# A change to a kernel

A Trainium2 kernel in Tile for eight cores. Each change is traced through the code before it is run; then its result is given, and at the end why.

## The inputs

From the reference program:

~~~python
D_MODEL = 2048
BATCH = 1
SEQ = 512
DEPTH = 2
CHUNK = 64
EPS = 1e-6
NEG = -1e30
CONV_K = 4
HD_A = 128
W_A = D_MODEL // 2
H_A = W_A // HD_A
LOOKBACK = 8
BAND = (LOOKBACK + 1) * CHUNK
REL_MAX = 256
H_B = 4
W_B = D_MODEL // 2
HD_B = W_B // H_B
FORGET_BIAS = 3.0
W_C = D_MODEL // 2
N_BLK_C = 8
BLK_C = W_C // N_BLK_C
C_RG = 8.0
HD_D = 128
W_D = D_MODEL // 2
H_D = W_D // HD_D
EV_SIZES = (W_A, W_A, W_A, W_A, W_B, W_B, W_B, W_B, W_B, 2 * H_B)
OD_SIZES = (W_C, W_C, W_D, W_D, W_D, W_D, H_D, H_D)
EV_IN = sum(EV_SIZES)
OD_IN = sum(OD_SIZES)
W_EV = W_A + W_B
W_OD = W_C + W_D
N_EVEN = (DEPTH + 1) // 2
N_ODD = DEPTH // 2
kernel_name = "hybrid_chunkattn_mlstm_rglru_gdn"
~~~

The reference program's inputs, by name, type and shape, before any split over the cores:

~~~text
x: bfloat16 [1, 512, 2048]
ev_norm: bfloat16 [1, 2048]
ev_w_in: bfloat16 [1, 2048, 9224]
ev_if_bias: bfloat16 [1, 8]
ev_qn_gain: bfloat16 [1, 128]
ev_kn_gain: bfloat16 [1, 128]
ev_rel_bias: bfloat16 [1, 8, 513]
ev_w_out: bfloat16 [1, 2048, 2048]
od_norm: bfloat16 [1, 2048]
od_w_in: bfloat16 [1, 2048, 6160]
od_conv_c_w: bfloat16 [1, 4, 1024]
od_conv_c_b: bfloat16 [1, 1024]
od_gate_w: bfloat16 [1, 8, 128, 256]
od_gate_b: bfloat16 [1, 2048]
od_lambda: bfloat16 [1, 1024]
od_conv_d_w: bfloat16 [1, 4, 3072]
od_a_log: bfloat16 [1, 8]
od_dt_bias: bfloat16 [1, 8]
od_onorm: bfloat16 [1, 128]
od_w_out: bfloat16 [1, 2048, 2048]
~~~

## The kernel

This version passes the check below. Parts that the changes do not touch are left out, as marked.

~~~python
import math
import ml_dtypes
import numpy as np
import concourse.bass as bass
# ... lines 5 to 10 stand in the diff
ALL = ("core_a", "core_b", "hbm")
GROUPS = [list(range(8))]
S = 512
D = 2048
EPS = 1e-6
NEG = -1e30
BLOCKS = [(0, 256), (256, 256)]
# ... lines 18 to 30 left out
def _tables():
    i = np.arange(128)
    s, t = i[:, None], i[None, :]
    tabs = [
        (s == t),
        np.ones((128, 128)),
        (s <= t),
        (s + t == 127),
# ... lines 39 to 54 stand in the diff
    V, A, G, T = nc.vector, nc.scalar, nc.gpsimd, nc.tensor
    out = outs[0]
    x = ins["x"]
    w1 = ins["ev_w_in"]
    w2 = ins["od_w_in"]
# ... lines 60 to 82 stand in the diff
            return PW.tile([128, 512], F32, name="pwt", tag="pwt")
        def ps(dt=F32):
# ... lines 85 to 90 stand in the diff
        tabs = pers("tabs", [128, ntab])
        nc.sync.dma_start(out=tabs[:, 0:256], in_=tabs_d[:, 0:256])
        xt = pers("xt", [128, 4, D])
        xv = x[0].rearrange("(n p) d -> p n d", p=128)
# ... lines 95 to 97 left out
        NV = 41
        vecs = pers("vecs", [NV, 128])
        nc.scalar.dma_start(out=vecs[0:16, :], in_=ins["ev_norm"][0].rearrange("(k p) -> k p", p=128))
        nc.scalar.dma_start(out=vecs[16:18, :], in_=ins["od_norm"][0].rearrange("(k p) -> k p", p=128))
        nc.scalar.dma_start(out=vecs[18:19, :], in_=ins["ev_qn_gain"][:, :])
        nc.scalar.dma_start(out=vecs[19:20, :], in_=ins["ev_kn_gain"][:, :])
        def wload(eng, pid, dst, src, c0, n):
# ... lines 105 to 111 stand in the diff
        wob = pers("wob", [128, 16, 128])
        wzb = pers("wzb", [128, 16, 128])
        h2 = sp // 2
        wload(nc.sync, sp, wq[:], w1, sp * 128, 128)
# ... lines 116 to 135 stand in the diff
        nc.scalar.dma_start(out=vecs[20:24, :], in_=ins["od_conv_c_w"][0])
        nc.scalar.dma_start(out=vecs[24:25, :], in_=ins["od_conv_c_b"][:, :])
        nc.scalar.dma_start(out=vecs[25:26, :], in_=ins["od_gate_b"][0:1, bass.ds(ap_ * 128, 128)])
        nc.scalar.dma_start(out=vecs[26:27, :], in_=ins["od_gate_b"][0:1, bass.ds(ap_ * 128 + 1024, 128)])
        nc.scalar.dma_start(out=vecs[27:28, :], in_=ins["od_lambda"][:, :])
# ... lines 141 to 143 left out
        V.tensor_copy(rel_row[0:1, 513:768], rel_row[0:1, 512:513].to_broadcast([1, 255]))
        nc.scalar.dma_start(out=rel_d[:, :], in_=rel_row[:])
        relq = wk("relq", [128, 512])
        nc.scalar.dma_start(out=relq[:], in_=bass.AP(rel_d, 129, [[1, 128], [1, 512]]))
        xs = pers("xs", [128, 4, 256])
        nc.sync.dma_start(out=xs[:], in_=x[0, :, bass.ds(sp * 256, 256)].rearrange("(n p) c -> p n c", p=128))
# ... lines 150 to 161 stand in the diff
        nc.sync.dma_start(out=wo2[:], in_=ins["od_w_out"][0].rearrange("(k p) c -> p k c", p=128))
        ident = tabs[:, 0:128]
        ones = tabs[:, 128:256]
# ... lines 165 to 173 stand in the diff
        V.tensor_copy(identf[:], ident)
        V.tensor_copy(onesf[:], ones)
        G.tensor_copy(Uf[:], tabs[:, 256:384])
        def const_col(name, val, n=1):
            t = pers(name, [128, n], F32)
            G.memset(t[:], val)
# ... lines 180 to 188 stand in the diff
        G.memset(zrow[:], 0.0)
        pv = ps(BF)
        T.transpose(pv[:, 0:NV], vecs[:], ident[0:NV, 0:NV])
        vc = pers("vc", [128, NV], F32)
# ... lines 193 to 211 stand in the diff
            V.tensor_scalar(v[:, 0:n], ss, inv, EPS, OP.mult, OP.add)
            G.tensor_tensor(r[:, 0:n], v[:, 0:n], c_mhalf[:, 0:n], OP.pow)
            return r
        def bcast_cols(dst_psum, cols, n):
            for i in range(n):
# ... lines 217 to 238 stand in the diff
            T.transpose(ptq[:, j * 128:(j + 1) * 128], relq[:, j * 128:(j + 1) * 128], ident)
        rqT = wk("rqT", [128, 512])
        V.tensor_copy(rqT[:], ptq[:, 0:512])
        pst = pw()
# ... lines 243 to 246 left out
        lam = col(27)
        sl = pers("sl", [128, 4], F32)
        V.scalar_tensor_tensor(sl[:, 0:1], lam, -1.0, lam, OP.mult, OP.max)
        A.activation(sl[:, 1:2], sl[:, 0:1], ACT.Exp, scale=-1.0)
        A.activation(sl[:, 2:3], sl[:, 1:2], ACT.Ln, bias=c_one[:])
        V.tensor_scalar(sl[:, 3:4], lam, -1.0, 0.0, OP.mult, OP.max)
# ... lines 253 to 268 stand in the diff
        kbT = pers("kbT", [128, 2, S])
        lfc = pers("lfc", [128, 4], F32)
        acol = pers("acol", [128, 4], F32)
        fcol = pers("fcol", [128, 4], F32)
        Mbc = pers("Mbc", [128, S], F32)
        x1T = pers("x1T", [128, 2, S])
        hal = pers("hal", [128, 4, S + 3])
# ... lines 276 to 321 stand in the diff
            A.activation(ab[:, 2, :], ab[:, 1, :], ACT.Ln, bias=c_one[:])
            V.scalar_tensor_tensor(lfc[:, i0:i0 + nq], lp, 0.0, ab[:, 2, :], OP.min, OP.subtract)
            pF = ps()
            for i in range(nq):
                ti = i0 + i
                T.matmul(pF[:, i:i + 1], lhsT=Uf[:], rhs=lfc[:, ti:ti + 1], start=True, stop=(ti == 0))
                for j in range(ti):
                    T.matmul(pF[:, i:i + 1], lhsT=onesf[:], rhs=lfc[:, j:j + 1], start=False, stop=(j == ti - 1))
            V.tensor_copy(fcol[:, i0:i0 + nq], pF[:, 0:nq])
            V.tensor_tensor(acol[:, i0:i0 + nq], li, fcol[:, i0:i0 + nq], OP.subtract)
            pa = pw()
            bcast_cols(pa, acol[:, i0:i0 + nq], nq)
            V.tensor_tensor_scan(Mbc[:, sl_], pa[:, 0:nt], zrow[:, 0:nt], 0.0 if b == 0 else Mbc[:, t0 - 1:t0], OP.max, OP.add)
# ... lines 335 to 379 stand in the diff
                    if n > 128:
                        A.activation(Wt[:, 128:n], Mbc[:, t0 + tb + 128:t0 + nt], ACT.Exp, scale=-1.0, bias=acol[:, j:j + 1])
                else:
                    A.activation(Wt[:, 0:n], Mbc[:, t0 + tb:t0 + nt], ACT.Exp, scale=-1.0, bias=acol[:, j:j + 1])
                PT = wk("PT", [128, nt], bufs=4)
                V.scalar_tensor_tensor(PT[:, 0:n], pS[:, 0:n], 1.0 / 16, Wt[:, 0:n], OP.mult, OP.mult)
                PTs.append((tb, PT))
            phT = pw()
# ... lines 388 to 393 left out
            for i in range(nq):
                ti = i0 + i
                pn = pw()
                for j in range(ti + 1):
                    tb, PT = PTs[j]
                    T.matmul(pn[:, 0:129], lhsT=PT[:, i * 128 - tb:(i + 1) * 128 - tb], rhs=vb[:, j, :], start=(j == 0), stop=(j == ti))
                dn = wk("dn", [128, 2], F32)
                A.activation(dn[:, 0:1], pn[:, 128:129], ACT.Abs)
# ... lines 402 to 427 stand in the diff
            letters = "abc"[:len(free)]
            pat = "R p " + " ".join(letters) + " -> S p R " + " ".join(letters)
            with tc.collective(replica_groups=GROUPS, shared_outs=[dst[:]], sems=1) as cc:
                (recv,) = cc.sems
                inc = cc.remote_dma_broadcast_einops(dst[:], src, remote_sem=recv, repeat=pat)
                cc.wait_inc(recv, inc, acquire=[dst[:]])
            return dst
        def mid(b, yall):
            t0, nt = BLOCKS[b]
            nq = nt // 128
            i0 = t0 // 128
            xsend = wk("xsend", [128, 2, nt])
            sqs = []
            for mt in range(2):
# ... lines 442 to 448 left out
                sq = wk("x1sq", [128, nt])
# ... lines 450 to 458 left out
            xall = gather("xall%d" % b, xsend[:], [2, nt])
            sall = gather("sall%d" % b, sss[:], [nq])
            return xall, sall
        def odd(b, xall, sall):
            t0, nt = BLOCKS[b]
            nq = nt // 128
            i0 = t0 // 128
            sl_ = slice(t0, t0 + nt)
            xsrc = lambda k: xall[:, k // 2, k % 2, :]
            ss2 = wk("ss2", [128, 4], F32)
            V.tensor_reduce(ss2[:, 0:nq], sall[:].rearrange("p r q -> p q r"), AX.X, OP.add)
            r2 = rsqrt_cols("r2", ss2[:, 0:nq], nq, 1.0 / D)
            r2h = wk("r2h", [128, 4], F32)
            V.tensor_scalar(r2h[:, 0:nq], r2[:, 0:nq], 0.5, None, OP.mult)
            prb = pw()
            bcast_cols(prb, r2, nq)
            R2 = wk("R2", [128, nt], F32)
            A.copy(R2[:], prb[:, 0:nt])
            def conv(g):
                p = proj(w2f, lambda w, k: w[:, k, g, :], xsrc, t0, nt)
                V.tensor_tensor(hal[:, g, 3 + t0:3 + t0 + nt], p[:, 0:nt], R2[:], OP.mult)
                pc = pw()
                for j in range(4):
# ... lines 482 to 516 stand in the diff
            dc = wk("dc", [128, 6, nq], F32)
            V.tensor_copy(dc[:, 0:2, :], pd[:, 0:2 * nq].rearrange("p (a q) -> p a q", a=2))
            dec, dl = dc[:, 0, :], dc[:, 1, :]
            V.tensor_scalar(dc[:, 2, :], dec, -1.0, None, OP.mult)
            V.tensor_tensor(dc[:, 3, :], dl, dec, OP.subtract)
# ... lines 522 to 528 stand in the diff
            m1 = wk("m1", [128, nt], F32)
            m2 = wk("m2", [128, nt], F32)
            for i in range(nq):
                cs = slice(i * 128, (i + 1) * 128)
                V.tensor_tensor(m1[:, cs], pdb[:, cs], m_incl, OP.add)
                V.scalar_tensor_tensor(m2[:, cs], pdb[:, cs], -1.0, m_str, OP.mult, OP.add)
# ... lines 535 to 538 left out
            for i in range(nq):
                cs = slice(i * 128, (i + 1) * 128)
                A.activation(gT[:, cs], m1[:, cs], ACT.Exp, bias=dc[:, 2, i:i + 1])
                A.activation(gm[:, cs], m2[:, cs], ACT.Exp, bias=dc[:, 0, i:i + 1])
            def l2(src, bias, name):
                sq = wk("l2sq", [128, nt])
                G.tensor_tensor(sq[:], src[:], src[:], OP.mult)
# ... lines 546 to 558 stand in the diff
            for i in range(nq):
                T.transpose(pk[:, i * 128:(i + 1) * 128], kT[:, i * 128:(i + 1) * 128], ident)
            kb = wk("kb", [128, nt])
            kd = wk("kd", [128, nt])
            for i in range(nq):
                cs = slice(i * 128, (i + 1) * 128)
                A.activation(kb[:, cs], pk[:, cs], ACT.Copy, scale=beta[:, 2, i:i + 1])
                A.activation(kd[:, cs], pk[:, cs], ACT.Copy, scale=dc[:, 3, i:i + 1])
            pv_ = ps(BF)
            for i in range(nq):
                T.transpose(pv_[:, i * 128:(i + 1) * 128], v2[:, i * 128:(i + 1) * 128], ident)
# ... lines 570 to 576 stand in the diff
                cs = slice(i * 128, (i + 1) * 128)
                T.matmul(pG[:, cs], lhsT=kT[:, cs], rhs=kT[:, cs], start=True, stop=True)
            for i in range(nq):
                cs = slice(i * 128, (i + 1) * 128)
                T.matmul(pH[:, cs], lhsT=kT[:, cs], rhs=qT[:, cs], start=True, stop=True)
            Am = wk("Am", [128, nt])
# ... lines 583 to 587 left out
            pA = ps(BF)
            for i in range(nq):
                cs = slice(i * 128, (i + 1) * 128)
                T.transpose(pA[:, cs], Am[:, cs], ident)
            AT = wk("AT", [128, nt])
# ... lines 593 to 611 stand in the diff
                    T.matmul(pY[:, cs], lhsT=B[:, cs], rhs=Tm[:, cs], start=True, stop=True)
                Y = wk("Y", [128, nt])
                A.copy(Y[:], pY[:, 0:nt])
                p2 = pw()
                for i in range(nq):
                    cs = slice(i * 128, (i + 1) * 128)
                    T.matmul(p2[:, cs], lhsT=Y[:, cs], rhs=TT[:, cs], start=True, stop=True)
                if l < 6:
# ... lines 620 to 625 left out
                    Tm = Tn
                Tn = wk("TT", [128, nt])
                V.tensor_tensor(Tn[:], TT[:], p2[:, 0:nt], OP.subtract)
                TT = Tn
# ... lines 630 to 642 left out
            y2 = wk("y2send", [128, 2, nt])
            for i in range(nq):
                ti = i0 + i
# ... lines 646 to 653 left out
                if ti < 3:
                    p2 = ps()
# ... lines 656 to 664 left out
                jk = wk("jk", [128, 128])
# ... lines 666 to 669 left out
                dg = wk("dgo", [128, 128])
                V.tensor_scalar(dg[:], ident, ro[:, 0:1], None, OP.mult)
                py = ps()
                T.matmul(py[:, 0:128], lhsT=yp[:], rhs=dg[:], start=True, stop=True)
                A.activation(y2[:, 1, cs], py[:, 0:128], ACT.Copy, scale=col(40))
            pc = conv(0)
            xc = wk("xc", [128, nt])
            A.activation(xc[:], pc[:, 0:nt], ACT.Identity, bias=col(24))
            prr = pw()
# ... lines 679 to 710 stand in the diff
            nq = nt // 128
            i0 = t0 // 128
            osend = wk("osend", [128, nq, 256])
            for i in range(nq):
                cs = slice(i * 128, (i + 1) * 128)
                p = pj()
# ... lines 717 to 719 left out
                for mt in range(2):
                    T.matmul(p[:, mt * 128:(mt + 1) * 128], lhsT=x1T[:, mt, t0 + i * 128:t0 + (i + 1) * 128], rhs=ident, start=False, stop=(mt == 1))
                V.tensor_copy(osend[:, i, :], p[:, 0:256])
            oall = gather("oall%d" % b, osend[:], [nq, 256])
            for i in range(nq):
                eng = nc.sync if i % 2 == 0 else nc.scalar
                eng.dma_start(out=out[0, t0 + i * 128:t0 + (i + 1) * 128, :].rearrange("p (r c) -> p r c", r=8), in_=oall[:, :, i, :])
# ... lines 727 to 737 stand in the diff
            y2s.append(gather("y2all%d" % b, y2[:], [2, BLOCKS[b][1]]))
        for b in range(NB):
            final(b, y2s[b])
~~~

## The check

Each version is built for the chip and then run in the instruction-level simulator with its race detector on. The run must end, and the outputs must be finite and agree with the reference within bounds. A version can fail by a data race, a semaphore race, a deadlock, NaN or inf, wrong values, a read of memory that it has not written, or a refusal by the build. The simulator fills memory that was never written with NaN and refuses most reads of bytes that still belong to an earlier tile. Tile gives a tile its slot at its first write; tiles of one tag take their slots in the order in which the code first writes them, while other ready work may be reordered; a deadlock over slots is found when the kernel is built.

## Change 1, to the kernel above

~~~diff
--- before.py
+++ after.py
@@ -5,6 +5,7 @@
 from concourse import mybir
 F32 = mybir.dt.float32
 BF = mybir.dt.bfloat16
+HF = mybir.dt.float16
 ACT = mybir.ActivationFunctionType
 OP = mybir.AluOpType
 AX = mybir.AxisListType
@@ -39,16 +40,17 @@
         np.where(s <= t, 0.0, NEG),
         np.where(t < s, 0.0, NEG),
     ]
+    strip = np.zeros((128, 512))
+    q, c = i[:, None], np.arange(512)[None, :]
+    strip[(c >= 448) & (q < 64)] = NEG
+    tabs.append(strip)
     for l in range(7):
         b = 1 << l
         m = (s // (2 * b) == t // (2 * b)) & (s % (2 * b) < b) & (t % (2 * b) >= b)
         tabs.append(m)
     b = 1
     tabs.append((s // 2 == t // 2) & (t % 2 < 1) & (s % 2 >= 1))
-    strip = np.zeros((128, 512))
-    q, c = i[:, None], np.arange(512)[None, :]
-    strip[(c >= 448) & (q < 64)] = NEG
-    full = np.concatenate([np.asarray(x, np.float32) for x in tabs] + [strip], axis=1)
+    full = np.concatenate([np.asarray(x, np.float32) for x in tabs], axis=1)
     return full.astype(ml_dtypes.bfloat16)
 def kernel(tc, ins, outs):
     nc = tc.nc
@@ -60,23 +62,20 @@
     import contextlib
     with contextlib.ExitStack() as es:
         P = es.enter_context(tc.tile_pool(name="pers", bufs=1))
-        W = es.enter_context(tc.tile_pool(name="work", bufs=2))
+        l1 = contextlib.ExitStack()
         PJ = es.enter_context(tc.tile_pool(name="pj", bufs=2, space=bass.MemoryType.PSUM))
         PW = es.enter_context(tc.tile_pool(name="pw", bufs=4, space=bass.MemoryType.PSUM))
         PS = es.enter_context(tc.tile_pool(name="ps", bufs=2, space=bass.MemoryType.PSUM))
-        shared = {
-            "w2f": "xt", "wo2": "wqb", "w2z": "wq",
-            "qhT": "k2", "qraw": "q2", "qsq": "l2sq", "t_wza": "v2", "t_wob": "th", "t_wzb": "kT",
-            "z_wza": "qT", "z_wob": "qd", "z_wzb": "AT", "Md": "m1", "Wt": "m2", "pe": "tr", "pT": "ti",
-            "qbT": "at", "qln": "l2ln", "ysend": "y2send", "xsend": "osend",
-            "relq": "m1", "rqT": "m2", "rel_row": "junk", "jk": "nm", "zs": "x1sq", "dgm": "dgo", "zr": "tm0", "tz": "tm1",
-        }
-        single = {"junk", "l1", "l2_", "thu", "ix", "u"}
+        cur = {"P": l1.enter_context(tc.tile_pool(name="l1p", bufs=1)), "W": l1.enter_context(tc.tile_pool(name="l1w", bufs=2))}
+        shared = {"w2f": "xt", "wo2": "wqb", "w2z": "wq"}
+        layer1 = {"wka", "wkb", "wv", "wza", "wob", "wzb", "xT", "qhT", "khT", "va", "vb", "kbT", "qbT", "sza", "szb", "Mbc",
+                  "strip", "dgx0", "dgx1", "dgx2", "dgx3", "xs", "vecs"}
+        single = {"junk", "junk2", "rel_row", "relq", "rqT", "z0", "z2"}
         def pers(name, shape, dt=BF):
-            return P.tile(shape, dt, name=name, tag=shared.get(name, name))
+            pool = cur["P"] if name in layer1 else P
+            return pool.tile(shape, dt, name=name, tag=shared.get(name, name))
         def wk(tag, shape, dt=BF, bufs=None):
-            tag_ = shared.get(tag, tag)
-            return W.tile(shape, dt, name=tag, tag=tag_, bufs=1 if tag_ in single else bufs)
+            return cur["W"].tile(shape, dt, name=tag, tag=tag, bufs=1 if tag in single else bufs)
         def pj():
             return PJ.tile([128, 512], F32, name="pjt", tag="pjt")
         def pw():
@@ -85,6 +84,7 @@
             return PS.tile([128, 512 if dt == F32 else 1024], dt, name="pst", tag="pst")
         sp = nc.sync.partition_id()
         ap_ = nc.scalar.partition_id()
+        A.preload_act_table_set("natural_log_exp_and_others")
         tabs_np = _tables()
         tabs_d = nc.inline_tensor(tabs_np, name="tabs")
         ntab = tabs_np.shape[1]
@@ -105,7 +105,7 @@
             eng.dma_start(out=dst, in_=src[0, :, bass.ds(c0, n)].rearrange("(k p) c -> p k c", p=128))
         wq = pers("wq", [128, 16, 128])
         wka = pers("wka", [128, 16, 128])
-        wv = pers("wv", [128, 16, 258])
+        wv = pers("wv", [128, 16, 264])
         wza = pers("wza", [128, 16, 128])
         wqb = pers("wqb", [128, 16, 256])
         wkb = pers("wkb", [128, 16, 256])
@@ -116,20 +116,22 @@
         wload(nc.sync, sp, wka[:], w1, sp * 128 + 1024, 128)
         wload(nc.sync, sp, wv[:, :, 0:128], w1, sp * 128 + 2048, 128)
         wload(nc.sync, sp, wv[:, :, 128:256], w1, sp * 128 + 6144, 128)
-        wload(nc.sync, sp, wv[:, :, 256:257], w1, h2 + 9216, 1)
-        wload(nc.sync, sp, wv[:, :, 257:258], w1, h2 + 9220, 1)
-        nc.sync.dma_start(out=tabs[:, 256:ntab], in_=tabs_d[:, 256:ntab])
+        nc.sync.dma_start(out=wv[:, :, 256:264], in_=w1[0, :, 9216:9224].rearrange("(k p) c -> p k c", p=128))
+        nc.sync.dma_start(out=tabs[:, 256:1280], in_=tabs_d[:, 256:1280])
         wload(nc.sync, sp, wqb[:], w1, h2 * 256 + 4096, 256)
         wload(nc.sync, sp, wkb[:], w1, h2 * 256 + 5120, 256)
         wload(nc.sync, sp, wza[:], w1, sp * 128 + 3072, 128)
         wload(nc.sync, sp, wob[:], w1, sp * 128 + 7168, 128)
         wload(nc.sync, sp, wzb[:], w1, sp * 128 + 8192, 128)
-        sc_row = pers("sc_row", [1, 4])
+        sc_row = pers("sc_row", [1, 32])
         ha = ap_ // 2
+        hot_d = nc.inline_tensor(np.eye(8).astype(ml_dtypes.bfloat16), name="onehot")
         nc.scalar.dma_start(out=sc_row[0:1, 0:1], in_=ins["ev_if_bias"][0:1, bass.ds(ha, 1)])
         nc.scalar.dma_start(out=sc_row[0:1, 1:2], in_=ins["ev_if_bias"][0:1, bass.ds(ha + 4, 1)])
         nc.scalar.dma_start(out=sc_row[0:1, 2:3], in_=ins["od_a_log"][0:1, 0:1])
         nc.scalar.dma_start(out=sc_row[0:1, 3:4], in_=ins["od_dt_bias"][0:1, 0:1])
+        nc.scalar.dma_start(out=sc_row[0:1, 4:12], in_=hot_d[bass.ds(ha, 1), :])
+        nc.scalar.dma_start(out=sc_row[0:1, 12:20], in_=hot_d[bass.ds(ap_, 1), :])
         rel_row = wk("rel_row", [1, 768])
         rel_d = nc.dram_tensor("rel_scratch", [1, 768], BF)
         nc.scalar.dma_start(out=rel_row[0:1, 0:513], in_=ins["ev_rel_bias"][0])
@@ -150,12 +152,13 @@
         wo1 = pers("wo1", [128, 16, 256])
         nc.sync.dma_start(out=wo1[:], in_=ins["ev_w_out"][0].rearrange("(k p) c -> p k c", p=128))
         w2f = pers("w2f", [128, 16, 5, 128])
-        for j, c0 in enumerate((0, 2048, 3072, 4096, 1024)):
+        w2z = pers("w2z", [128, 16, 144])
+        wload(nc.sync, sp, w2f[:, :, 0, :], w2, sp * 128, 128)
+        nc.sync.dma_start(out=tabs[:, 1280:ntab], in_=tabs_d[:, 1280:ntab])
+        nc.sync.dma_start(out=w2z[:, :, 128:144], in_=w2[0, :, 6144:6160].rearrange("(k p) c -> p k c", p=128))
+        wload(nc.sync, sp, w2z[:, :, 0:128], w2, sp * 128 + 5120, 128)
+        for j, c0 in ((2, 3072), (1, 2048), (3, 4096), (4, 1024)):
             wload(nc.sync, sp, w2f[:, :, j, :], w2, sp * 128 + c0, 128)
-        w2z = pers("w2z", [128, 16, 130])
-        wload(nc.sync, sp, w2z[:, :, 0:128], w2, sp * 128 + 5120, 128)
-        wload(nc.sync, sp, w2z[:, :, 128:129], w2, sp + 6144, 1)
-        wload(nc.sync, sp, w2z[:, :, 129:130], w2, sp + 6152, 1)
         gw = pers("gw", [128, 256])
         nc.sync.dma_start(out=gw[:], in_=ins["od_gate_w"][0, 0])
         wo2 = pers("wo2", [128, 16, 256])
@@ -165,9 +168,9 @@
         J = tabs[:, 384:512]
         m_incl = tabs[:, 512:640]
         m_str = tabs[:, 640:768]
-        lvT = [tabs[:, 768 + 128 * l:896 + 128 * l] for l in range(7)]
-        lv0 = tabs[:, 768 + 896:768 + 1024]
-        stripm = tabs[:, 1792:2304]
+        stripm = tabs[:, 768:1280]
+        lvT = [tabs[:, 1280 + 128 * l:1408 + 128 * l] for l in range(7)]
+        lv0 = tabs[:, 1280 + 896:1280 + 1024]
         identf = pers("identf", [128, 128], F32)
         onesf = pers("onesf", [128, 128], F32)
         Uf = pers("Uf", [128, 128], F32)
@@ -180,9 +183,7 @@
             return t
         c_eps = const_col("c_eps", EPS)
         c_mhalf = const_col("c_mhalf", -0.5, 4)
-        c_lnh = const_col("c_lnh", math.log(0.5))
-        c_lnq = const_col("c_lnq", math.log(0.5 * 128.0 ** -0.5))
-        c_rg = const_col("c_rg", 0.5 * math.log(2.0) - math.log(2.0))
+        c_lnq = const_col("c_lnq", -0.5 * math.log(128.0))
         c_one = const_col("c_one", 1.0)
         c_zero = const_col("c_zero", 0.0)
         zrow = pers("zrow", [128, 256], F32)
@@ -193,19 +194,6 @@
         V.tensor_copy(vc[:], pv[:, 0:NV])
         def col(j):
             return vc[:, j:j + 1]
-        xT = pers("xT", [128, 16, S])
-        ssx = pers("ssx", [128, 4], F32)
-        for k in range(16):
-            pt = ps(BF)
-            for n in range(4):
-                T.transpose(pt[:, n * 128:(n + 1) * 128], xt[:, n, k * 128:(k + 1) * 128], ident)
-            if k % 2 == 0:
-                V.tensor_scalar(xT[:, k, :], pt[:, 0:512], col(k), None, OP.mult)
-            else:
-                A.activation(xT[:, k, :], pt[:, 0:512], ACT.Copy, scale=col(k))
-        for n in range(4):
-            junk = wk("junk", [128, D])
-            A.activation(junk[:], xt[:, n, :], ACT.Square, accum_out=ssx[:, n:n + 1])
         def rsqrt_cols(name, ss, n, inv):
             v = wk("rsv", [128, 4], F32)
             r = wk(name, [128, 4], F32)
@@ -217,22 +205,38 @@
                 dg = wk("dgf", [128, 128], F32)
                 V.tensor_scalar(dg[:], identf[:], cols[:, i:i + 1], None, OP.mult)
                 T.matmul(dst_psum[:, i * 128:(i + 1) * 128], lhsT=onesf[:], rhs=dg[:], start=True, stop=True)
-        rx0 = rsqrt_cols("rx", ssx[:], 4, 1.0 / D)
-        rx = pers("rxp", [128, 4], F32)
-        V.tensor_copy(rx[:], rx0[:])
-        Rbc = pers("Rbc", [128, S], F32)
-        prb = pw()
-        bcast_cols(prb, rx, 4)
-        A.copy(Rbc[:], prb[:])
+        xT = pers("xT", [128, 16, S], HF)
+        ssx = pers("ssx", [128, 8], F32)
+        ssa = pers("ssa", [128, 4], F32)
+        dgx = []
+        XA = 1088
+        for n in range(4):
+            junk = wk("junk", [128, XA])
+            A.activation(junk[:], xt[:, n, 0:XA], ACT.Square, accum_out=ssx[:, 2 * n:2 * n + 1])
+            junk2 = wk("junk2", [128, D - XA])
+            V.tensor_tensor_reduce(junk2[:], xt[:, n, XA:D], xt[:, n, XA:D], 1.0, 0.0, OP.mult, OP.add, ssx[:, 2 * n + 1:2 * n + 2])
+            V.tensor_tensor(ssa[:, n:n + 1], ssx[:, 2 * n:2 * n + 1], ssx[:, 2 * n + 1:2 * n + 2], OP.add)
+            r = rsqrt_cols("rx", ssa[:, n:n + 1], 1, 1.0 / D)
+            dg = pers("dgx%d" % n, [128, 128], HF)
+            V.tensor_scalar(dg[:], ident, r[:, 0:1], None, OP.mult)
+            dgx.append(dg)
+        for k in range(16):
+            pt = pw() if k % 2 == 0 else ps()
+            for n in range(4):
+                T.matmul(pt[:, n * 128:(n + 1) * 128], lhsT=xt[:, n, k * 128:(k + 1) * 128], rhs=dgx[n][:], start=True, stop=True)
+            if k % 2 == 0:
+                V.tensor_scalar(xT[:, k, :], pt[:], col(k), None, OP.mult)
+            else:
+                A.activation(xT[:, k, :], pt[:], ACT.Copy, scale=col(k))
         psc = ps()
-        T.matmul(psc[:, 0:4], lhsT=ones[0:1, :], rhs=sc_row[:], start=True, stop=True)
-        scb = pers("scb", [128, 4], F32)
-        V.tensor_copy(scb[:], psc[:, 0:4])
+        T.matmul(psc[:, 0:20], lhsT=ones[0:1, :], rhs=sc_row[0:1, 0:20], start=True, stop=True)
+        scb = pers("scb", [128, 20], F32)
+        V.tensor_copy(scb[:], psc[:, 0:20])
         nexpal = pers("nexpal", [128, 1], F32)
         A.activation(nexpal[:], scb[:, 2:3], ACT.Exp)
         V.tensor_scalar(nexpal[:], nexpal[:], -1.0, None, OP.mult)
-        gqk = pers("gqk", [128, 1], F32)
-        V.scalar_tensor_tensor(gqk[:], col(18), 128.0 ** -0.5, col(19), OP.mult, OP.mult)
+        gqs = pers("gqs", [128, 1], F32)
+        V.tensor_scalar(gqs[:], col(18), 128.0 ** -0.5, None, OP.mult)
         strip = pers("strip", [128, 512])
         ptq = ps(BF)
         for j in range(4):
@@ -253,16 +257,16 @@
         u4 = pers("u4", [128, 1], F32)
         n4 = pers("n4", [128, 1], F32)
         V.tensor_tensor(u4[:], sl[:, 2:3], sl[:, 3:4], OP.add)
-        V.tensor_scalar(u4[:], u4[:], 4.0, None, OP.mult)
+        V.tensor_scalar(u4[:], u4[:], 8.0, None, OP.mult)
         V.tensor_scalar(n4[:], u4[:], -1.0, None, OP.mult)
-        gbh = pers("gbh", [128, 2], F32)
-        V.tensor_scalar(gbh[:], vc[:, 25:27], 0.5, None, OP.mult)
+        n8 = pers("n8", [128, 1], F32)
+        V.tensor_scalar(n8[:], u4[:], -2.0, None, OP.mult)
         dgw = pers("dgw", [128, 16, 128])
         for g in range(4):
             for j in range(4):
                 src = 20 + j if g == 0 else 28 + 4 * (g - 1) + j
                 V.tensor_scalar(dgw[:, g * 4 + j, :], ident, col(src), None, OP.mult)
-        khT = pers("khT", [128, S])
+        khT = pers("khT", [128, S], HF)
         va = pers("va", [128, 4, 128])
         vb = pers("vb", [128, 4, 129])
         G.memset(vb[:, :, 128:129], 1.0)
@@ -276,46 +280,75 @@
         G.memset(hal[:, :, 0:3], 0.0)
         hst = pers("hst", [128, S], F32)
         sbf = [pers("sbf%d" % i, [128, 128]) for i in range(5)]
+        def sig_ln(z, n, tag, dt=F32, split=True):
+            e = wk(tag, [128, n], F32)
+            A.activation(e[:], z, ACT.Exp, scale=-1.0)
+            A.activation(e[:], e[:], ACT.Ln, bias=c_one[:])
+            return e
+        def silu_into(dst, z, n, tag):
+            e = sig_ln(z, n, tag)
+            A.activation(e[:], e[:], ACT.Exp, scale=-1.0)
+            V.tensor_tensor(dst, z, e[:], OP.mult)
         def proj(wt, sel, src, t0, nt):
             p = pj()
             for k in range(16):
                 T.matmul(p[:, 0:nt], lhsT=sel(wt, k), rhs=src(k), start=(k == 0), stop=(k == 15))
             return p
-        def even(b):
+        qhT = pers("qhT", [128, S], HF)
+        qbT = pers("qbT", [128, 2, S])
+        gc = pers("gc", [128, 2, 4], F32)
+        sza = pers("sza", [128, S])
+        szb = pers("szb", [128, S])
+        def even_proj():
+            full = lambda k: xT[:, k, :]
+            def qk_norm(wt, dst, gain):
+                p = proj(wt, lambda w, k: w[:, k, :], full, 0, S)
+                sq = wk("qsq", [128, S])
+                A.activation(sq[:], p[:], ACT.Square)
+                p2 = pw()
+                T.matmul(p2[:], lhsT=ones, rhs=sq[:], start=True, stop=True)
+                lg = wk("qln", [128, S], F32)
+                A.activation(lg[:], p2[:], ACT.Ln, scale=1.0 / 128, bias=c_eps[:])
+                A.activation(lg[:], lg[:], ACT.Exp, scale=-0.5)
+                V.scalar_tensor_tensor(dst, p[:], gain, lg[:], OP.mult, OP.mult)
+            qk_norm(wq, qhT[:], gqs[:])
+            qk_norm(wka, khT[:], col(19))
+            for ti in range(4):
+                p = pj()
+                for k in range(16):
+                    T.matmul(p[:, 0:264], lhsT=xT[:, k, ti * 128:(ti + 1) * 128], rhs=wv[:, k, :], start=(k == 0), stop=(k == 15))
+                A.copy(va[:, ti, :], p[:, 0:128])
+                V.tensor_copy(vb[:, ti, 0:128], p[:, 128:256])
+                hs = wk("hs", [128, 2, 4], F32)
+                V.tensor_tensor(hs[:], p[:, 256:264].rearrange("p (a h) -> p a h", a=2), scb[:, 4:8].unsqueeze(1).to_broadcast([128, 2, 4]), OP.mult)
+                V.tensor_reduce(gc[:, :, ti], hs[:], AX.X, OP.add)
+            V.tensor_tensor(gc[:], gc[:], scb[:, 0:2].unsqueeze(2).to_broadcast([128, 2, 4]), OP.add)
+            for c in range(2):
+                p = proj(wqb, lambda w, k: w[:, k, c * 128:(c + 1) * 128], full, 0, S)
+                A.copy(qbT[:, c, :], p[:])
+            for c in range(2):
+                p = proj(wkb, lambda w, k: w[:, k, c * 128:(c + 1) * 128], full, 0, S)
+                V.tensor_copy(kbT[:, c, :], p[:])
+            def zpre(wt, tag):
+                p = proj(wt, lambda w, k: w[:, k, :], full, 0, S)
+                z = wk(tag, [128, S], F32, bufs=1)
+                V.tensor_scalar(z[:], p[:], -44.0, None, OP.max)
+                return z
+            za = zpre(wza, "z0")
+            silu_into(sza[:], za[:], S, "z1")
+            ob = zpre(wob, "z2")
+            eo = sig_ln(ob[:], S, "z1")
+            zb = zpre(wzb, "z0")
+            ez = sig_ln(zb[:], S, "z1")
+            G.tensor_tensor(eo[:], eo[:], ez[:], OP.add)
+            A.activation(eo[:], eo[:], ACT.Exp, scale=-1.0)
+            V.tensor_tensor(szb[:], zb[:], eo[:], OP.mult)
+        def even(b, evp):
             t0, nt = BLOCKS[b]
             nq = nt // 128
             i0 = t0 // 128
             sl_ = slice(t0, t0 + nt)
-            xsrc = lambda k: xT[:, k, sl_]
-            R = Rbc[:, sl_]
-            def qk_norm(wt, dst, gain):
-                p = proj(wt, lambda w, k: w[:, k, :], xsrc, t0, nt)
-                raw = wk("qraw", [128, nt])
-                V.tensor_tensor(raw[:], p[:, 0:nt], R, OP.mult)
-                sq = wk("qsq", [128, nt])
-                G.tensor_tensor(sq[:], raw[:], raw[:], OP.mult)
-                p2 = pw()
-                T.matmul(p2[:, 0:nt], lhsT=ones, rhs=sq[:], start=True, stop=True)
-                lg = wk("qln", [128, nt], F32)
-                A.activation(lg[:], p2[:, 0:nt], ACT.Ln, scale=1.0 / 128, bias=c_eps[:])
-                A.activation(lg[:], lg[:], ACT.Exp, scale=-0.5)
-                if gain is None:
-                    V.tensor_tensor(dst, raw[:], lg[:], OP.mult)
-                else:
-                    V.scalar_tensor_tensor(dst, raw[:], gain, lg[:], OP.mult, OP.mult)
-            qhT = wk("qhT", [128, nt])
-            qk_norm(wq, qhT[:], gqk[:])
-            qk_norm(wka, khT[:, sl_], None)
-            gc = wk("gc", [128, 2, nq], F32)
-            for i in range(nq):
-                ti = i0 + i
-                p = pj()
-                for k in range(16):
-                    T.matmul(p[:, 0:258], lhsT=xT[:, k, ti * 128:(ti + 1) * 128], rhs=wv[:, k, :], start=(k == 0), stop=(k == 15))
-                A.activation(va[:, ti, :], p[:, 0:128], ACT.Copy, scale=rx[:, ti:ti + 1])
-                A.activation(vb[:, ti, 0:128], p[:, 128:256], ACT.Copy, scale=rx[:, ti:ti + 1])
-                V.scalar_tensor_tensor(gc[:, :, i], p[:, 256:258], rx[:, ti:ti + 1], scb[:, 0:2], OP.mult, OP.add)
-            li, lp = gc[:, 0, :], gc[:, 1, :]
+            li, lp = gc[:, 0, i0:i0 + nq], gc[:, 1, i0:i0 + nq]
             ab = wk("gab", [128, 3, nq], F32)
             V.scalar_tensor_tensor(ab[:, 0, :], lp, -1.0, lp, OP.mult, OP.max)
             A.activation(ab[:, 1, :], ab[:, 0, :], ACT.Exp, scale=-1.0)
@@ -335,45 +368,36 @@
             Md = wk("Md", [128, nt], F32)
             for i in range(nq):
                 G.tensor_tensor(Md[:, i * 128:(i + 1) * 128], Mbc[:, t0 + i * 128:t0 + (i + 1) * 128], m_incl, OP.subtract)
-            Pm = []
+            poT = pw()
             for i in range(nq):
                 ti = i0 + i
                 nk = (ti + 1) * 128
                 psx = pw()
-                T.matmul(psx[:, 0:nk], lhsT=qhT[:, i * 128:(i + 1) * 128], rhs=khT[:, 0:nk], start=True, stop=False)
+                T.matmul(psx[:, 0:nk], lhsT=qhT[:, ti * 128:(ti + 1) * 128], rhs=khT[:, 0:nk], start=True, stop=False)
                 T.matmul(psx[:, 0:nk], lhsT=ident, rhs=strip[:, 512 - nk:512], start=False, stop=True)
                 mx = wk("mx", [128, 3], F32)
                 V.tensor_reduce(mx[:, 0:1], psx[:, 0:nk], AX.X, OP.max, negate=True)
-                pe = wk("pe", [128, 512])
+                pe = wk("pe", [128, 512], HF)
                 A.activation(pe[:, 0:nk], psx[:, 0:nk], ACT.Exp, bias=mx[:, 0:1], accum_out=mx[:, 1:2])
                 V.reciprocal(mx[:, 2:3], mx[:, 1:2])
-                dg = wk("dgs", [128, 128])
-                V.tensor_scalar(dg[:], ident, mx[:, 2:3], 0.5, OP.mult, OP.mult)
+                dg = wk("dgs", [128, 128], HF)
+                V.tensor_scalar(dg[:], ident, mx[:, 2:3], None, OP.mult)
                 pt = pw()
                 for j in range(ti + 1):
                     T.matmul(pt[:, j * 128:(j + 1) * 128], lhsT=pe[:, j * 128:(j + 1) * 128], rhs=dg[:], start=True, stop=True)
-                pT = wk("pT", [128, 512], bufs=nq)
+                pT = wk("pT", [128, 512], HF)
                 A.copy(pT[:, 0:nk], pt[:, 0:nk])
-                Pm.append(pT)
-            qbT = wk("qbT", [128, 2, nt])
-            for c in range(2):
-                p = proj(wqb, lambda w, k: w[:, k, c * 128:(c + 1) * 128], xsrc, t0, nt)
-                V.tensor_tensor(qbT[:, c, :], p[:, 0:nt], R, OP.mult)
-            for c in range(2):
-                p = proj(wkb, lambda w, k: w[:, k, c * 128:(c + 1) * 128], xsrc, t0, nt)
-                V.tensor_tensor(kbT[:, c, sl_], p[:, 0:nt], R, OP.mult)
-            poT = pw()
-            for i in range(nq):
-                ti = i0 + i
                 for j in range(ti + 1):
-                    T.matmul(poT[:, i * 128:(i + 1) * 128], lhsT=va[:, j, :], rhs=Pm[i][:, j * 128:(j + 1) * 128], start=(j == 0), stop=(j == ti))
+                    T.matmul(poT[:, i * 128:(i + 1) * 128], lhsT=va[:, j, :], rhs=pT[:, j * 128:(j + 1) * 128], start=(j == 0), stop=(j == ti))
+            ysend = wk("ysend", [128, 2, nt])
+            V.tensor_tensor(ysend[:, 0, :], poT[:, 0:nt], sza[:, sl_], OP.mult)
             PTs = []
             for j in range(i0 + nq):
                 tb = max(0, j * 128 - t0)
                 n = nt - tb
                 pS = pw()
                 for c in range(2):
-                    T.matmul(pS[:, 0:n], lhsT=kbT[:, c, j * 128:(j + 1) * 128], rhs=qbT[:, c, tb:nt], start=(c == 0), stop=(c == 1))
+                    T.matmul(pS[:, 0:n], lhsT=kbT[:, c, j * 128:(j + 1) * 128], rhs=qbT[:, c, t0 + tb:t0 + nt], start=(c == 0), stop=(c == 1))
                 Wt = wk("Wt", [128, nt], F32)
                 if j >= i0:
                     A.activation(Wt[:, 0:128], Md[:, tb:tb + 128], ACT.Exp, scale=-1.0, bias=acol[:, j:j + 1])
@@ -402,26 +426,11 @@
                 V.tensor_tensor(dn[:, 0:1], dn[:, 0:1], mcol[:, i:i + 1], OP.max)
                 V.reciprocal(dn[:, 1:2], dn[:, 0:1])
                 dg = wk("dgm", [128, 128])
-                V.tensor_scalar(dg[:], ident, dn[:, 1:2], 0.25, OP.mult, OP.mult)
+                V.tensor_scalar(dg[:], ident, dn[:, 1:2], None, OP.mult)
                 nm = wk("nm", [128, 128])
                 A.copy(nm[:], pn[:, 0:128])
                 T.matmul(phT[:, i * 128:(i + 1) * 128], lhsT=nm[:], rhs=dg[:], start=True, stop=True)
-            ysend = wk("ysend", [128, 2, nt])
-            def zraw(wt):
-                p = proj(wt, lambda w, k: w[:, k, :], xsrc, t0, nt)
-                z = wk("z_" + wt.name[:3], [128, nt])
-                V.tensor_tensor(z[:], p[:, 0:nt], R, OP.mult)
-                th = wk("t_" + wt.name[:3], [128, nt])
-                A.activation(th[:], z[:], ACT.Tanh, scale=0.5)
-                return z, th
-            za, ta = zraw(wza)
-            V.scalar_tensor_tensor(za[:], ta[:], 1.0, za[:], OP.add, OP.mult)
-            V.tensor_tensor(ysend[:, 0, :], poT[:, 0:nt], za[:], OP.mult)
-            ob, to = zraw(wob)
-            zb, tb_ = zraw(wzb)
-            V.scalar_tensor_tensor(zb[:], tb_[:], 1.0, zb[:], OP.add, OP.mult)
-            V.scalar_tensor_tensor(zb[:], to[:], 1.0, zb[:], OP.add, OP.mult)
-            V.tensor_tensor(ysend[:, 1, :], phT[:, 0:nt], zb[:], OP.mult)
+            V.tensor_tensor(ysend[:, 1, :], phT[:, 0:nt], szb[:, sl_], OP.mult)
             return ysend
         def gather(name, src, free):
             dst = P.tile([128, 8] + free, src.dtype, name=name, tag="gat%d" % (free[0] * (free[1] if len(free) > 1 else 1)), bufs=3)
@@ -482,35 +491,37 @@
                     T.matmul(pc[:, 0:nt], lhsT=dgw[:, g * 4 + j, :], rhs=hal[:, g, t0 + j:t0 + j + nt], start=(j == 0), stop=(j == 3))
                 return pc
             def silu2(pc, name):
-                th = wk("th", [128, nt])
-                A.activation(th[:], pc[:, 0:nt], ACT.Tanh, scale=0.5)
+                z = wk("cz", [128, nt], F32)
+                V.tensor_scalar(z[:], pc[:, 0:nt], -44.0, None, OP.max)
                 r = wk(name, [128, nt])
-                V.scalar_tensor_tensor(r[:], th[:], 1.0, pc[:, 0:nt], OP.add, OP.mult)
+                silu_into(r[:], z[:], nt, "cze")
                 return r
+            zs = wk("zs", [128, nq, 128])
+            ac = wk("ac", [128, 8, nq], F32)
+            for i in range(nq):
+                p = pj()
+                for k in range(16):
+                    T.matmul(p[:, 0:144], lhsT=xall[:, k // 2, k % 2, i * 128:(i + 1) * 128], rhs=w2z[:, k, :], start=(k == 0), stop=(k == 15))
+                zr = wk("zr", [128, 128], F32)
+                V.tensor_scalar(zr[:], p[:, 0:128], r2[:, i:i + 1], -44.0, OP.mult, OP.max)
+                silu_into(zs[:, i, :], zr[:], 128, "zre")
+                hs = wk("hs", [128, 2, 8], F32)
+                V.tensor_tensor(hs[:], p[:, 128:144].rearrange("p (a h) -> p a h", a=2), scb[:, 12:20].unsqueeze(1).to_broadcast([128, 2, 8]), OP.mult)
+                V.tensor_reduce(ac[:, 0:2, i], hs[:], AX.X, OP.add)
+            V.tensor_tensor(ac[:, 0:2, 0:nq], ac[:, 0:2, 0:nq], r2[:, 0:nq].unsqueeze(1).to_broadcast([128, 2, nq]), OP.mult)
+            V.tensor_scalar(ac[:, 0, :], ac[:, 0, :], scb[:, 3:4], None, OP.add)
+            apre = ac[:, 0, :]
+            V.scalar_tensor_tensor(ac[:, 2, :], apre, -1.0, apre, OP.mult, OP.max)
+            V.tensor_scalar(ac[:, 3, :], ac[:, 1, :], -44.0, None, OP.max)
+            A.activation(ac[:, 2:4, :], ac[:, 2:4, :], ACT.Exp, scale=-1.0)
+            A.activation(ac[:, 2:4, :], ac[:, 2:4, :], ACT.Ln, bias=c_one[:])
+            beta = wk("beta", [128, 4, nq], F32)
+            A.activation(beta[:, 0, :], ac[:, 3, :], ACT.Exp, scale=-1.0)
+            V.scalar_tensor_tensor(ac[:, 5, :], apre, 0.0, ac[:, 2, :], OP.max, OP.add)
+            V.tensor_scalar(ac[:, 6, :], ac[:, 5, :], nexpal[:], None, OP.mult)
             k2 = silu2(conv(2), "k2")
             q2 = silu2(conv(1), "q2")
             v2 = silu2(conv(3), "v2")
-            zs = wk("zs", [128, nq, 128])
-            ac = wk("ac", [128, 8, nq], F32)
-            for i in range(nq):
-                p = pj()
-                for k in range(16):
-                    T.matmul(p[:, 0:130], lhsT=xall[:, k // 2, k % 2, i * 128:(i + 1) * 128], rhs=w2z[:, k, :], start=(k == 0), stop=(k == 15))
-                tz = wk("tz", [128, 128])
-                A.activation(tz[:], p[:, 0:128], ACT.Tanh, scale=r2h[:, i:i + 1])
-                zr = wk("zr", [128, 128])
-                V.tensor_scalar(zr[:], p[:, 0:128], r2h[:, i:i + 1], None, OP.mult)
-                V.scalar_tensor_tensor(zs[:, i, :], tz[:], 1.0, zr[:], OP.add, OP.mult)
-                V.scalar_tensor_tensor(ac[:, 0, i:i + 1], p[:, 128:129], r2[:, i:i + 1], scb[:, 3:4], OP.mult, OP.add)
-                A.activation(ac[:, 1, i:i + 1], p[:, 129:130], ACT.Tanh, scale=r2h[:, i:i + 1])
-            apre = ac[:, 0, :]
-            beta = wk("beta", [128, 4, nq], F32)
-            V.tensor_scalar(beta[:, 0, :], ac[:, 1, :], 1.0, 0.5, OP.add, OP.mult)
-            V.scalar_tensor_tensor(ac[:, 2, :], apre, -1.0, apre, OP.mult, OP.max)
-            A.activation(ac[:, 3, :], ac[:, 2, :], ACT.Exp, scale=-1.0)
-            A.activation(ac[:, 4, :], ac[:, 3, :], ACT.Ln, bias=c_one[:])
-            V.scalar_tensor_tensor(ac[:, 5, :], apre, 0.0, ac[:, 4, :], OP.max, OP.add)
-            V.tensor_scalar(ac[:, 6, :], ac[:, 5, :], nexpal[:], None, OP.mult)
             pd = ps()
             T.matmul(pd[:, 0:nq], lhsT=Uf[:], rhs=ac[:, 6, :], start=True, stop=True)
             T.matmul(pd[:, nq:2 * nq], lhsT=onesf[:], rhs=ac[:, 6, :], start=True, stop=True)
@@ -522,7 +533,6 @@
             A.activation(dc[:, 3, :], dc[:, 3, :], ACT.Exp)
             A.activation(dc[:, 4, :], dl, ACT.Exp)
             A.activation(dc[:, 5, :], dec, ACT.Exp)
-            V.tensor_scalar(beta[:, 1, :], beta[:, 0, :], 0.5, None, OP.mult)
             V.tensor_tensor(beta[:, 2, :], beta[:, 0, :], dc[:, 5, :], OP.mult)
             pdb = pw()
             bcast_cols(pdb, dec, nq)
@@ -546,13 +556,13 @@
                 p2 = pw()
                 T.matmul(p2[:, 0:nt], lhsT=ones, rhs=sq[:], start=True, stop=True)
                 lg = wk("l2ln", [128, nt], F32)
-                A.activation(lg[:], p2[:, 0:nt], ACT.Ln, scale=0.25, bias=c_eps[:])
-                A.activation(lg[:], lg[:], ACT.Exp, scale=-0.5, bias=bias[:])
+                A.activation(lg[:], p2[:, 0:nt], ACT.Ln, bias=c_eps[:])
+                A.activation(lg[:], lg[:], ACT.Exp, scale=-0.5, bias=bias)
                 d = wk(name, [128, nt])
                 V.tensor_tensor(d[:], src[:], lg[:], OP.mult)
                 return d
-            kT = l2(k2, c_lnh, "kT")
-            qT = l2(q2, c_lnq, "qT")
+            kT = l2(k2, 0.0, "kT")
+            qT = l2(q2, c_lnq[:], "qT")
             qd = wk("qd", [128, nt])
             G.tensor_tensor(qd[:], qT[:], E[:], OP.mult)
             pk = ps(BF)
@@ -570,7 +580,7 @@
             vbt = wk("vbt", [128, nt])
             for i in range(nq):
                 cs = slice(i * 128, (i + 1) * 128)
-                A.activation(vbt[:, cs], pv_[:, cs], ACT.Copy, scale=beta[:, 1, i:i + 1])
+                A.activation(vbt[:, cs], pv_[:, cs], ACT.Copy, scale=beta[:, 0, i:i + 1])
             pG = pw()
             pH = pw()
             for i in range(nq):
@@ -593,19 +603,19 @@
             V.tensor_copy(AT[:], pA[:, 0:nt])
             Tm = wk("Tm", [128, nt])
             TT = wk("TT", [128, nt])
-            for i in range(nq):
-                cs = slice(i * 128, (i + 1) * 128)
-                t_ = wk("tm0", [128, 128])
-                G.tensor_tensor(t_[:], Am[:, cs], lv0, OP.mult)
-                V.tensor_tensor(Tm[:, cs], ident, t_[:], OP.subtract)
-                t_ = wk("tm1", [128, 128])
-                G.tensor_tensor(t_[:], AT[:, cs], lvT[0], OP.mult)
-                V.tensor_tensor(TT[:, cs], ident, t_[:], OP.subtract)
+            def rep_(m):
+                return m.unsqueeze(1).to_broadcast([128, nq, 128])
+            def v3(t):
+                return t[:].rearrange("p (q c) -> p q c", q=nq)
+            t_ = wk("tm0", [128, nt])
+            V.tensor_tensor(v3(t_), v3(Am), rep_(lv0), OP.mult)
+            V.tensor_tensor(v3(Tm), rep_(ident), v3(t_), OP.subtract)
+            t_ = wk("tm1", [128, nt])
+            V.tensor_tensor(v3(t_), v3(AT), rep_(lvT[0]), OP.mult)
+            V.tensor_tensor(v3(TT), rep_(ident), v3(t_), OP.subtract)
             for l in range(1, 7):
                 B = wk("Bl", [128, nt], bufs=3)
-                for i in range(nq):
-                    cs = slice(i * 128, (i + 1) * 128)
-                    G.tensor_tensor(B[:, cs], AT[:, cs], lvT[l], OP.mult)
+                V.tensor_tensor(v3(B), v3(AT), rep_(lvT[l]), OP.mult)
                 pY = pw()
                 for i in range(nq):
                     cs = slice(i * 128, (i + 1) * 128)
@@ -679,32 +689,44 @@
             T.matmul(prr[:, 0:nt], lhsT=gw[:, 0:128], rhs=xc[:], start=True, stop=True)
             pri = pw()
             T.matmul(pri[:, 0:nt], lhsT=gw[:, 128:256], rhs=xc[:], start=True, stop=True)
-            tr = wk("tr", [128, nt], F32)
-            A.activation(tr[:], prr[:, 0:nt], ACT.Tanh, scale=0.5, bias=gbh[:, 0:1])
-            ti_ = wk("ti", [128, nt], F32)
-            A.activation(ti_[:], pri[:, 0:nt], ACT.Tanh, scale=0.5, bias=gbh[:, 1:2])
+            def gate(pp, j, tag):
+                z = wk("cz", [128, nt], F32)
+                V.tensor_scalar(z[:], pp[:, 0:nt], vc[:, 25 + j:26 + j], -44.0, OP.add, OP.max)
+                e = sig_ln(z[:], nt, tag)
+                A.activation(e[:], e[:], ACT.Exp, scale=-1.0)
+                return e
+            tr = gate(prr, 0, "tr")
+            ti_ = gate(pri, 1, "ti")
             at = wk("at", [128, nt], F32)
-            A.activation(at[:], tr[:], ACT.Exp, scale=n4[:], bias=n4[:])
-            th = wk("thu", [128, nt], F32)
-            A.activation(th[:], tr[:], ACT.Tanh, scale=u4[:], bias=u4[:])
-            V.tensor_scalar(th[:], th[:], 1e-18, None, OP.max)
-            l1 = wk("l1", [128, nt], F32)
-            A.activation(l1[:], th[:], ACT.Ln)
-            l2_ = wk("l2_", [128, nt], F32)
-            A.activation(l2_[:], th[:], ACT.Ln, bias=c_one[:])
-            G.tensor_tensor(l1[:], l1[:], l2_[:], OP.subtract)
-            A.activation(l1[:], l1[:], ACT.Exp, scale=0.5, bias=c_rg[:])
+            A.activation(at[:], tr[:], ACT.Exp, scale=n4[:])
+            wv_ = wk("thu", [128, nt], F32)
+            G.tensor_scalar(wv_[:], tr[:], u4[:], 2.0, OP.mult, OP.mult)
+            om = wk("l1", [128, nt], F32)
+            A.activation(om[:], tr[:], ACT.Exp, scale=n8[:])
+            V.tensor_scalar(om[:], om[:], -1.0, 1.0, OP.mult, OP.add)
+            pl = wk("l2_", [128, nt], F32)
+            G.tensor_scalar(pl[:], wv_[:], -0.25, 1.0, OP.mult, OP.add)
+            G.tensor_tensor(pl[:], pl[:], wv_[:], OP.mult)
+            G.tensor_scalar(pl[:], pl[:], -1.0 / 3, 1.0, OP.mult, OP.add)
+            G.tensor_tensor(pl[:], pl[:], wv_[:], OP.mult)
+            G.tensor_scalar(pl[:], pl[:], -0.5, 1.0, OP.mult, OP.add)
+            G.tensor_tensor(pl[:], pl[:], wv_[:], OP.mult)
+            mk = wk("mk", [128, nt], mybir.dt.uint8)
+            V.tensor_scalar(mk[:], wv_[:], 0.1, None, OP.is_lt)
+            V.copy_predicated(om[:], mk[:], pl[:])
+            V.tensor_scalar(om[:], om[:], 1e-18, None, OP.max)
+            A.activation(om[:], om[:], ACT.Ln)
+            A.activation(om[:], om[:], ACT.Exp, scale=0.5)
             ix = wk("ix", [128, nt], F32)
-            V.scalar_tensor_tensor(ix[:], ti_[:], 1.0, xc[:], OP.add, OP.mult)
-            G.tensor_tensor(ix[:], ix[:], l1[:], OP.mult)
+            G.tensor_tensor(ix[:], ti_[:], xc[:], OP.mult)
+            G.tensor_tensor(ix[:], ix[:], om[:], OP.mult)
             V.tensor_tensor_scan(hst[:, sl_], at[:], ix[:], 0.0 if b == 0 else hst[:, t0 - 1:t0], OP.mult, OP.add)
             p = proj(w2f, lambda w, k: w[:, k, 4, :], xsrc, t0, nt)
-            zc = wk("zc", [128, nt])
+            zc = wk("cz", [128, nt], F32)
             V.tensor_tensor(zc[:], p[:, 0:nt], R2[:], OP.mult)
-            tzc = wk("tzc", [128, nt])
-            A.activation(tzc[:], zc[:], ACT.Tanh, scale=0.5)
-            V.scalar_tensor_tensor(zc[:], tzc[:], 1.0, zc[:], OP.add, OP.mult)
-            V.scalar_tensor_tensor(y2[:, 0, :], zc[:], 0.5, hst[:, sl_], OP.mult, OP.mult)
+            V.tensor_scalar(zc[:], zc[:], -44.0, None, OP.max)
+            silu_into(zc[:], zc[:], nt, "cze")
+            V.tensor_tensor(y2[:, 0, :], zc[:], hst[:, sl_], OP.mult)
             return y2
         def final(b, yall):
             t0, nt = BLOCKS[b]
@@ -727,11 +749,14 @@
         NB = len(BLOCKS)
         mids = []
         ys = []
+        evp = even_proj()
         for b in range(NB):
-            y = even(b)
+            y = even(b, evp)
             ys.append(gather("yall%d" % b, y[:], [2, BLOCKS[b][1]]))
         for b in range(NB):
             mids.append(mid(b, ys[b]))
+        l1.close()
+        cur["W"] = es.enter_context(tc.tile_pool(name="l2w", bufs=2))
         y2s = []
         for b in range(NB):
             y2 = odd(b, *mids[b])
~~~

### Trace

1. The hunks in order.
 - `HF` is added.
 - `_tables` moves `strip` ahead of the level masks.
 - The pools become `P` plus `l1p`/`l1w`, with `shared` cut to three pairs.
 - An activation table preload is added.
 - `wv` widens to 264 columns, `sc_row` to 32 and `w2z` to 144. One-hot rows replace the one-column loads, and the sync DMAs are reordered.
 - The table slices and constants change.
 - `xT` becomes normalised fp16, built through diagonal matmuls with `dgx`.
 - `scb` has 20 columns; `u4` and `n4` are rescaled, and `n8` is added.
 - `even_proj` is hoisted out of `even`. Every Tanh becomes Exp/Ln.
 - The `even` attention merges its two loops.
 - The `odd` gates, l2, beta, level masks and RG-LRU are rewritten.
 - `l1.close()` is called, then `l2w` opens.

2. Table offsets. Six 128-wide tables end at 768 and `strip` takes 768:1280. The seven levels take 1280:2176 and the last mask 2176:2304. The readers are `tabs[:, 768:1280]`, `1280 + 128 * l` and `1280 + 896 = 2176`. The loads are 0:256, 256:1280 and 1280:2304, with no gap and no overlap. The late part is read only in `odd`, after its DMA in program order, so Tile adds the wait.

3. Can the sync queue wait for ever? `w2f` takes the `xt` slot, so its DMA waits for the Square, the reduce and the 64 `xt` matmuls. Those need `vc` (from `vecs`, scalar queue), `ident` (tabs 0:256) and `xt`. The `wq`, `wv`, `xs` and `wo1` loads precede `w2f` on sync. `w2z` then waits for `wq`, whose last reader is `qk_norm(wq, ...)`, and `wo2` waits for `wqb`, last read in `even_proj`. Everything queued behind serves only `odd` and `final`. No cycle forms.

4. Normalised x. `ssx[:, 2n]` covers columns 0:1088 and `ssx[:, 2n+1]` covers 1088:2048; `ssa` adds them. `r` is mean square plus EPS to the power -0.5. With `lhsT=xt[:, n, k*128:...]` and `rhs=dgx[n]`, the output is [feature, token] scaled by token, in columns n*128 of one bank. Each matmul has `start=True`; clearing the bits loses nothing, since nothing accumulates across them. Tags `rsv` and `rx` rotate over two slots, and `r` is consumed at once. The pairing of bf16 with fp16 operands is a build question: the Trainium skill names no ban, and does not state permission either, so some doubt stays here.

5. Gates. `wv[:, :, 256:264]` holds four input and four forget columns. `scb[:, 4:8]` is the one-hot row `ha` (0 to 3), and the sum over X leaves one column. `gc[:, :, ti]` is [128, 2] fp32, and the bias `scb[:, 0:2]` is added. In `odd`, `scb[:, 12:20]` is the row of `ap_` and columns 6144:6160 are eight plus eight. `sc_row[0:1, 20:32]` is never written. Is it read? The matmul takes `sc_row[0:1, 0:20]`, so no.

6. Numeric limits. `sig_ln` computes ln(1+exp(-z)). Each z is first clamped to at least -44, so exp is at most 1.3e19, finite. For large z the term is 0 and the sigmoid 1. In `szb` the sum reaches 88 and exp(-88) is merely tiny. `pe` is at most 1 in fp16, thanks to the negated row max.

7. Factors. The old 0.5 on `dgs` paired with (1+tanh)*z; both go. The 0.25 on `dgm` goes with the two doubled terms. `k2`, `q2` and `v2` are no longer doubled, so Ln has scale 1, `c_lnq` is -0.5 ln 128, and `vbt` uses `beta[:, 0]`. The norm gain is split between `gqs` and `col(19)`. For RG-LRU, `u4` = 8·sp and `at` = exp(-8·sp·sigma). `wv_` = 16·sp·sigma and `om` = 1-exp(-w); the polynomial is w(1-w/2(1-w/3(1-w/4))), the right series, chosen below 0.1. The clamp at 1e-18 precedes Ln. All agree.

8. Do removed names survive? `Rbc`, `rx`, `gqk`, `gbh`, `c_lnh` and `c_rg` have no printed reader left. `beta[:, 1]` is no longer written, and the printed reader moved to 0. Lines 583-587 and 646-669 are left out, so nothing is claimed for them.

9. PSUM in `even`. First writes in `pw` run psx0, pt0, poT, psx1, pt1 over four slots. psx0 is free after Exp and pt0 after `A.copy`, so psx1 and pt1 can proceed while `poT` is held. Group i=0 of `poT` (j=0..ti) finishes issuing before group i=1 begins. Matmuls complete in program order, so the second `start=True` clears bits of a finished sum only. `poT` is freed by the `ysend[:, 0, :]` multiply, before `phT` fills.

10. SBUF tags. `z1` has two slots: the e of `sza`, then `eo`, then `ez` in the first slot, free after `silu_into`. `z0` has one: `zb` waits for `za`, whose last reader precedes it. `pT` has two and is used within its trip. `PT` has four for j up to 3. `cz` and `cze` are read out before they rotate twice. `gat512` keeps three slots and the same order: xall1 follows yall0, y2all1 follows xall0 (read in `odd(0)`). No stuck slot.

11. Pool lifetime. `l1.close()` comes after both `mid` calls. Names in `layer1` are read in set-up, `even_proj`, `even` and, for `xs`, presumably `mid`, whose line is not printed. `odd` and `final` read `x1T`, `hal`, `hst`, `dgw`, `w2f`, `vc`, `tabs`, all in `P`, and gathered tiles, also in `P`. `wk` looks up `cur["W"]` at the call, so `odd` uses `l2w`. The pools nest last-in first-out, and reuse of the bytes waits for their accessors.

12. Space. `P` is about 89 KB with three 8192-byte gather slots. `l1p` is about 66 KB, 16384 of it `xT`. `l1w` is about 43 KB. The sum is near 198 KB against some 213 KB, and `l2w` replaces 109 KB with less. The margin exceeds 5 KiB.

13. Other operands. GpSimd's new operations (`G.tensor_scalar`, `pl`, `ix`, `eo`) touch SBUF tiles only. `hs` reads one PSUM input. The broadcasts in `rep_` and `v3` are [128, 2, 128] on both sides. The exact builder signatures of `tensor_tensor_reduce`, `copy_predicated` and `preload_act_table_set` are not printed; the calls are consistent in shape.

14. Weighing. No fault was traced. The riskiest new access is `l2w` over the bytes of `l1p`/`l1w`; it is closed by `l1.close()` standing after the last `mid` and by `P` holding what `odd` reads. What remains is refusal of an unfamiliar operation or of mixed bf16/fp16 matmuls. The forecast is a pass.

Verdict before the run: it passes the check (chance of passing: 76 in 100).

### Result

The version passed the check.

## Why change 1 passed

A near version was refused by the build:

~~~text
ValueError: Not enough space for pool "work" with 81.5625 kb per partition, max_allocated=0 in MemoryType.SB. There was 56.96875 kb per partition left
Pool allocated at kernel.py:77
~~~

From that version to this one:

~~~diff
--- before.py
+++ after.py
@@ -63,21 +63,18 @@
     with contextlib.ExitStack() as es:
         P = es.enter_context(tc.tile_pool(name="pers", bufs=1))
-        W = es.enter_context(tc.tile_pool(name="work", bufs=2))
+        l1 = contextlib.ExitStack()
         PJ = es.enter_context(tc.tile_pool(name="pj", bufs=2, space=bass.MemoryType.PSUM))
         PW = es.enter_context(tc.tile_pool(name="pw", bufs=4, space=bass.MemoryType.PSUM))
         PS = es.enter_context(tc.tile_pool(name="ps", bufs=2, space=bass.MemoryType.PSUM))
-        shared = {
-            "junk2": "l2_",
-            "w2f": "xt", "wo2": "wqb", "w2z": "wq",
-            "qsq": "l2sq", "Md": "m1", "Wt": "m2", "pe": "vq1", "pT": "vq2",
-            "qln": "l2ln", "ysend": "y2send", "xsend": "osend",
-            "relq": "m1", "rqT": "m2", "rel_row": "junk", "jk": "nm", "dgm": "dgo", "zs": "x1sq",
-        }
-        single = {"junk", "l1", "l2_", "thu", "ix", "u"}
+        cur = {"P": l1.enter_context(tc.tile_pool(name="l1p", bufs=1)), "W": l1.enter_context(tc.tile_pool(name="l1w", bufs=2))}
+        shared = {"w2f": "xt", "wo2": "wqb", "w2z": "wq"}
+        layer1 = {"wka", "wkb", "wv", "wza", "wob", "wzb", "xT", "qhT", "khT", "va", "vb", "kbT", "qbT", "sza", "szb", "Mbc",
+                  "strip", "dgx0", "dgx1", "dgx2", "dgx3", "xs", "vecs"}
+        single = {"junk", "junk2", "rel_row", "relq", "rqT", "z0", "z2"}
         def pers(name, shape, dt=BF):
-            return P.tile(shape, dt, name=name, tag=shared.get(name, name))
+            pool = cur["P"] if name in layer1 else P
+            return pool.tile(shape, dt, name=name, tag=shared.get(name, name))
         def wk(tag, shape, dt=BF, bufs=None):
-            tag_ = shared.get(tag, tag)
-            return W.tile(shape, dt, name=tag, tag=tag_, bufs=1 if tag_ in single else bufs)
+            return cur["W"].tile(shape, dt, name=tag, tag=tag, bufs=1 if tag in single else bufs)
         def pj():
             return PJ.tile([128, 512], F32, name="pjt", tag="pjt")
@@ -215,6 +212,6 @@
         XA = 1088
         for n in range(4):
-            junk = wk("junk", [128, D])
-            A.activation(junk[:, 0:XA], xt[:, n, 0:XA], ACT.Square, accum_out=ssx[:, 2 * n:2 * n + 1])
+            junk = wk("junk", [128, XA])
+            A.activation(junk[:], xt[:, n, 0:XA], ACT.Square, accum_out=ssx[:, 2 * n:2 * n + 1])
             junk2 = wk("junk2", [128, D - XA])
             V.tensor_tensor_reduce(junk2[:], xt[:, n, XA:D], xt[:, n, XA:D], 1.0, 0.0, OP.mult, OP.add, ssx[:, 2 * n + 1:2 * n + 2])
@@ -759,4 +756,6 @@
         for b in range(NB):
             mids.append(mid(b, ys[b]))
+        l1.close()
+        cur["W"] = es.enter_context(tc.tile_pool(name="l2w", bufs=2))
         y2s = []
         for b in range(NB):
~~~

The easiest place to break was SBUF space. The near version kept a single `work` pool, opened right after `pers` and alive to the end, so layer-1 and layer-2 work tags needed room together with every persistent tile. Its message says so: 81.5625 kb wanted, 56.96875 kb left, a shortage of 24.59375 kb.

The passing version splits storage by lifetime. `pool = cur["P"] if name in layer1 else P` sends `xT`, `wka`, `wkb`, `wv` and the other layer-1 tiles to `l1p`. Layer-1 work goes to `l1w`. `l1.close()` then gives both back before `cur["W"] = es.enter_context(tc.tile_pool(name="l2w", bufs=2))` opens, so layer-2 work lies over dead layer-1 bytes instead of beside them. The rule, that pools open together must fit together, comes from the message.

The reuse is sound in the printed lines: `l1.close()` follows the last `mid`. What `odd` and `final` are seen to read (`x1T`, `hal`, `hst`, `dgw`, `vc`, `w2f`, gathered tiles) is in `P`, and `gather` names `P` itself. Tile orders new writes after old accessors. The `junk` cut to `XA` columns saves only 1,920 bytes, so the split carries the fit.

The trace in hindsight. Steps 11 and 12 decided it: pool lifetime and space. Step 12's totals are estimates; parts of the tile list are left out, so they are not confirmed, and only the build settles the fit. Step 11 guessed at `xs` in `mid`, a left-out line. The factors of step 7 and the `z1` slots of step 10 recount correctly. The pass settles the doubts of steps 4 and 13, for builder and simulator: bf16 with fp16 matmul operands, and the unfamiliar calls. On a chip: not run.

To carry over. When a change adds long-lived tiles to a kernel with phases, add up the pools that are open at the same time; if a pool is closed to make room, check that every tile read after the close lives in a pool that stays open.
